# A change to a kernel

A Trainium2 kernel in Tile. Each change is traced through the code before it is run; then its result is given, and at the end why.

## The inputs

From the reference program:

~~~python
D_MODEL = 1024
BATCH = 1
SEQ = 256
DEPTH = 1
CHUNK = 64
QBLOCK = 128
SB_HEADS = 8
SB_HEAD_DIM = 64
SB_WIDTH = SB_HEADS * SB_HEAD_DIM
HG_HEADS = 8
HG_KDIM = 64
HG_VDIM = 64
HG_WIDTH = HG_HEADS * HG_KDIM
HG_VWIDTH = HG_HEADS * HG_VDIM
N_BRANCHES = 2
N_GROUPS = 4
EXPERTS_PER_GROUP = 4
N_EXPERTS = N_GROUPS * EXPERTS_PER_GROUP
TOP_K_INNER = 2
D_EXPERT = 512
IN_COLS = 3 * SB_WIDTH + 2 * HG_WIDTH + 2 * HG_VWIDTH + N_BRANCHES * D_MODEL
EPS = 1e-6
kernel_name = 'hybrid_stickbreak_hgrn2_hmoe'
_drawn_inputs = setup_inputs
def setup_inputs(seed: int = 0) -> dict:
    key = jax.random.key(seed)
    ks = jax.random.split(key, 17)
    f32 = jnp.float32
    def nrm(k, shape, scale):
        return jax.random.normal(k, shape, f32) * scale
    return {
        'x': nrm(ks[0], (BATCH, SEQ, D_MODEL), 1.0),
        'ln1_g': 1.0 + nrm(ks[1], (DEPTH, D_MODEL), 0.02),
        'w_in': nrm(ks[2], (DEPTH, D_MODEL, IN_COLS), D_MODEL ** -0.5),
        'w_branch_sb': nrm(ks[3], (DEPTH, SB_WIDTH, D_MODEL), SB_WIDTH ** -0.5),
        'w_branch_hg': nrm(ks[4], (DEPTH, HG_VWIDTH, D_MODEL), HG_VWIDTH ** -0.5),
        'hg_norm_g': 1.0 + nrm(ks[5], (DEPTH, HG_VWIDTH), 0.02),
        'hg_lb_logits': nrm(ks[6], (DEPTH + 1, HG_WIDTH), 0.1),
        'w_out': nrm(ks[7], (DEPTH, D_MODEL, D_MODEL), D_MODEL ** -0.5),
        'ln2_g': 1.0 + nrm(ks[8], (DEPTH, D_MODEL), 0.02),
        'w_router_group': nrm(ks[9], (DEPTH, D_MODEL, N_GROUPS), D_MODEL ** -0.5),
        'b_router_group': nrm(ks[10], (DEPTH, N_GROUPS), 0.01),
        'w_router_expert': nrm(ks[11], (DEPTH, D_MODEL, N_EXPERTS), D_MODEL ** -0.5),
        'b_router_expert': nrm(ks[12], (DEPTH, N_EXPERTS), 0.01),
        'w_exp_gate': nrm(ks[13], (DEPTH, N_EXPERTS, D_MODEL, D_EXPERT), D_MODEL ** -0.5),
        'w_exp_up': nrm(ks[14], (DEPTH, N_EXPERTS, D_MODEL, D_EXPERT), D_MODEL ** -0.5),
        'w_exp_down': nrm(ks[15], (DEPTH, N_EXPERTS, D_EXPERT, D_MODEL), D_EXPERT ** -0.5),
        'final_g': 1.0 + nrm(ks[16], (D_MODEL,), 0.02),
    }
def setup_inputs(seed=0):
    import zlib
    import numpy as np
    out = dict(_drawn_inputs(seed))
    spreads = {}
    factors = {'hg_norm_g': 5.07,
     'hg_lb_logits': 3.515,
     'ln2_g': 3.441,
     'b_router_group': 5.835,
     'b_router_expert': 6.584,
     'final_g': 2.864}
    for name, (base, spread) in spreads.items():
        noise = np.random.default_rng([zlib.crc32(name.encode()), seed]).standard_normal(out[name].shape)
        drawn = base * np.exp(spread * noise) if base else spread * noise
        out[name] = __import__('jax').numpy.asarray(drawn.astype(out[name].dtype))
    for name, factor in factors.items():
        out[name] = (out[name] * factor).astype(out[name].dtype)
    return out
~~~

## The kernel

This version passes the check below. Parts that the changes do not touch are left out, as marked.

~~~python
import contextlib
from contextlib import ExitStack
import concourse.bass as bass
import concourse.tile as tile
from concourse import mybir
from concourse.masks import make_identity
from concourse._compat import with_exitstack
F32 = mybir.dt.float32
F32R = mybir.dt.float32r
BF16 = mybir.dt.bfloat16
I32 = mybir.dt.int32
AF = mybir.ActivationFunctionType
ALU = mybir.AluOpType
AX = mybir.AxisListType
PSUM = bass.MemoryType.PSUM
P = 128
NTOK = 256
D = 1024
KT = D // P
NE = 16
DE = 512
CAP = 64
EPS = 1e-6
THRESH = CAP
@with_exitstack
def hybrid_kernel(ctx: ExitStack, tc: tile.TileContext, x, ln1_g, w_in, w_bsb, w_bhg, hg_norm_g,
                  hg_lb, w_out, ln2_g, w_rg, b_rg, w_re, b_re, w_gate, w_up, w_down, final_g, out):
    nc = tc.nc
    cp = ctx.enter_context(tc.tile_pool(name="cp", bufs=1))
    bp = ctx.enter_context(tc.tile_pool(name="bp", bufs=1, reuse_waits="tile"))
    ps = ctx.enter_context(tc.tile_pool(name="ps", bufs=1, space=PSUM, reuse_waits="tile"))
    x, ln1_g, w_in, w_bsb, w_bhg = x[0], ln1_g[0], w_in[0], w_bsb[0], w_bhg[0]
    hg_norm_g, w_out, ln2_g = hg_norm_g[0], w_out[0], ln2_g[0]
    w_rg, b_rg, w_re, b_re = w_rg[0], b_rg[0], w_re[0], b_re[0]
    w_gate, w_up, w_down = w_gate[0], w_up[0], w_down[0]
# ... lines 36 to 38 left out
    def nosync(ins, after):
        tc.add_manual_dep(ins, after.name, mybir.DependencyInfo(
            mybir.DependencyClass.NoSync, mybir.DependencyReason.DATA), reason="table order")
    def act_set(name):
        ld = nc.scalar.preload_act_table_set(name).ins
        for i in special + barrier:
            nosync(ld, i)
        special.clear()
        barrier[:] = [ld]
    def act(out_, in_, func, **kw):
        i = nc.scalar.activation(out_, in_, func, **kw)
        if func in (AF.Exp, AF.Ln, AF.Sigmoid, AF.Silu):
            for b in barrier:
                nosync(i.ins, b)
            special.append(i.ins)
        return i
    EXPLN, SIGM, SILU = "natural_log_exp_and_others", "sigmoid_and_others", "silu_and_others"
    ctx.enter_context(tc.manual_schedule(engines={mybir.EngineType.PE}))
    def blk(tag, shape, dt=F32, name=None):
        return bp.tile([P] + list(shape), dt, name=name or tag, tag=tag)
    x2 = blk("x", [2, D], name="x2")
    xv = x.rearrange("(t p) d -> p t d", p=P)
    for c0 in (0, 512):
        nc.sync.dma_start(x2[:, :, c0:c0 + 512], xv[:, :, c0:c0 + 512])
    rowt = blk("w0", [6, P], name="rowt")
    rowa, rows = rowt[0:8, 0], rowt[0:20, 1]
    nc.scalar.dma_start(rowa, ln1_g.rearrange("(k p) -> k p", p=P))
    act_set(EXPLN)
    nc.scalar.dma_start(rows[0:8], hg_lb.rearrange("r (k p) -> (r k) p", p=P))
    nc.scalar.dma_start(rows[8:12], hg_norm_g.rearrange("(k p) -> k p", p=P))
    nc.scalar.dma_start(rows[12:20], ln2_g.rearrange("(k p) -> k p", p=P))
    row4 = rowt[:, 2:6].rearrange("p a b -> p (a b)")
    nc.scalar.dma_start(row4[0:2], ln2_g.rearrange("(k c) -> k c", c=512))
    ident = cp.tile([P, P], F32, name="ident")
    make_identity(nc, ident)
    epst = cp.tile([P, 1], F32, name="epst")
    nc.vector.memset(epst, EPS)
    LV = [1, 2, 4, 8, 16, 32, 64]
# ... lines 77 to 79 left out
    tro = cp.tile([P, 2, P], F32R, name="tro")
# ... lines 81 to 85 left out
    for c0 in (0, 256):
# ... lines 87 to 98 left out
    def level_masks(after):
        nosync(nc.gpsimd.memset(lmask, 1.0).ins, after)
        for i, B in enumerate(LV):
            mv = lmask[:, i].rearrange("p (n b) -> p n b", b=B)
            n = 64 // B
            nc.gpsimd.affine_select(mv, mv, [[-2 * B, n], [0, B]], ALU.is_ge, 0.0, base=0,
                                    channel_multiplier=1)
            nc.gpsimd.affine_select(mv, mv, [[2 * B, n], [0, B]], ALU.is_ge, 0.0, base=B - 1,
                                    channel_multiplier=-1)
    iota1 = cp.tile([P, CAP], F32, name="iota1")
    nc.gpsimd.iota(iota1, [[1, CAP]], base=512, channel_multiplier=0,
                   allow_small_or_imprecise_dtypes=True)
    trib = cp.tile([P, P], BF16, name="trib")
    nc.gpsimd.memset(trib, 1.0)
    nc.gpsimd.affine_select(trib, trib, [[1, P]], ALU.is_ge, 0.0, base=0, channel_multiplier=-1)
    nc.gpsimd.affine_select(trib, trib, [[-1, P]], ALU.not_equal, 512.0, base=0, channel_multiplier=1)
    oneb = cp.tile([P, P], BF16, name="oneb")
    nc.vector.memset(oneb, 1.0)
    ltri = cp.tile([P, 4, 4], F32, name="ltri")
    nc.gpsimd.memset(ltri, 1.0)
    nc.gpsimd.affine_select(ltri, ltri, [[1, 4], [-1, 4]], ALU.is_gt, 0.0, base=0, channel_multiplier=0)
    def warm(n, tag):
        pw = ps.tile([P, P], F32, name="warm%d" % warm.n, tag=tag)
        warm.n += 1
        for i in range(n):
            nc.tensor.matmul(pw, ident, ident, start=True, stop=True)
    warm.n = 0
    warm(5, "A1")
    pts = [ps.tile([P, 2, NTOK], F32, name="pt%d" % k2, tag=["B0", "B1", "C0", "C1"][k2]) for k2 in range(4)]
    def x_tr(k):
        for t in range(2):
            nc.tensor.transpose(pts[k // 2][:, k % 2, t * P:(t + 1) * P], x2[:, t, k * P:(k + 1) * P], ident)
    g1c = cp.tile([P, 8], F32, name="g1c")
    cols = cp.tile([P, 28], F32, name="cols")
    pcol = ps.tile([P, 32], F32, name="pcol", tag="D0")
    nc.tensor.transpose(pcol[:, 0:8], rowa, ident[:8, :8])
    marks = {"g1c": nc.vector.tensor_copy(g1c, pcol[:, 0:8]).ins}
    warm(2, "A1")
    for k in range(KT):
        x_tr(k)
    def rms_scale(dst, ss, n, nm):
        v = cp.tile(list(ss.shape), F32, name="v_" + nm)
        y = cp.tile(list(ss.shape), F32, name="y_" + nm)
        act(y, ss, AF.Ln, bias=epst, scale=1.0 / n)
        marks["half"] = nc.vector.tensor_scalar(v, ss, -0.5 / n, -0.5 * EPS, ALU.mult, ALU.add).ins
        marks["exp"] = act(y, y, AF.Exp, scale=-0.5).ins
        nc.vector.tensor_scalar(v, y, y, v, ALU.mult, ALU.mult)
        nc.vector.tensor_scalar(dst, v, 1.5, y, ALU.add, ALU.mult)
    ring = ["r%d" % i for i in range(3)]
    state = {"n": 0, "tags": list(ring)}
    def load(src, shape, tag=None, parts=1):
        tags = state["tags"]
        load.n += 1
        if tag is None:
            tag = tags[state["n"] % len(tags)]
            state["n"] += 1
        w = blk(tag, shape, name="wt%d" % load.n)
        if parts == 1:
            nc.sync.dma_start(w, src)
        return w
    load.n = 0
    def split(raw, shape, k, pieces=1, pool=()):
        split.n += 1
        h = blk("sh%d" % (split.n % 2), shape, F32R, name="h%s" % k)
        l = blk("sl%d" % (split.n % 2), shape, F32R, name="l%s" % k)
        n = shape[0] // pieces
        for i in range(pieces):
            sl = slice(i * n, i * n + n)
            marks["split"] = act(h[:, sl], raw[:, sl], AF.Copy).ins
            low = (nc.gpsimd if i in pool else nc.vector).tensor_sub(l[:, sl], raw[:, sl], h[:, sl].bitcast(F32))
        marks["low"] = low.ins
        return h, l
    split.n = 0
    def mm3(dst, pairs):
        n = len(pairs)
        for i, ((ah, al), (bh, bl)) in enumerate(pairs):
            nc.tensor.matmul(dst, ah, bh, start=i == 0, stop=False)
            nc.tensor.matmul(dst, ah, bl, start=False, stop=False)
            nc.tensor.matmul(dst, al, bh, start=False, stop=i == n - 1)
    wv = w_in.rearrange("(k p) c -> p k c", p=P)
    COLS = [8, 9, 6, 7, 12, 13, 0, 2, 1, 3]
    WIDE = [4, 10, 14, 16, 18, 20]
    NCH = len(COLS)
    NUN = NCH + 2 * len(WIDE)
    chunks = {}
    def pre(n):
        if NCH <= n < NUN:
            c, kh = WIDE[(n - NCH) // 2], (n - NCH) % 2
            raw = load(wv[:, 4 * kh:4 * kh + 4, c * 256:c * 256 + 512], [4, 512])
            chunks[n] = split(raw, [4, 512], "p%d_%d" % (c, kh), pieces=2)
        elif n < NCH:
            c = COLS[n]
            raw = load(wv[:, :, c * 256:(c + 1) * 256], [KT, 256], parts=2 if n == 1 else 1)
            for k in (0, 4) if n == 1 else ():
                nc.sync.dma_start(raw[:, k:k + 4], wv[:, k:k + 4, c * 256:(c + 1) * 256])
            chunks[n] = split(raw, [KT, 256], "p%d" % c, pieces=2)
    hTH = blk("tH", [KT, NTOK], F32R, "hTH")
    hTL = blk("tL", [KT, NTOK], F32R, "hTL")
    xn = blk("m0", [2, D], name="xn")
    ss1 = cp.tile([P, 2], F32, name="ss1")
    ssp = cp.tile([P, 2, 2], F32, name="ssp")
    fac = cst[:, 1344:1600]
    def first():
        raw = load(None, [KT, 256], parts=4)
        c = COLS[0] * 256
        h = blk("sh1", [KT, 256], F32R, name="hfirst")
        l = blk("sl1", [KT, 256], F32R, name="lfirst")
        for i in range(4):
            nc.sync.dma_start(raw[:, 2 * i:2 * i + 2], wv[:, 2 * i:2 * i + 2, c:c + 256])
        prev = {}
        def then(key, i):
            if key in prev:
                nosync(i.ins, prev[key])
            prev[key] = i.ins
            return i.ins
        def gh(k):
            marks["hT"] = then("act", act(hTH[:, k], pts[k // 2][:, k % 2], AF.Copy, scale=g1c[:, k:k + 1]))
        def gl(k):
            marks["hL"] = then("dve", nc.vector.scalar_tensor_tensor(
                hTL[:, k], pts[k // 2][:, k % 2], g1c[:, k:k + 1], hTH[:, k].bitcast(F32), ALU.mult, ALU.subtract))
        def wh(i):
            sl = slice(2 * i, 2 * i + 2)
            if i < 1:
                then("dve", nc.vector.tensor_copy(h[:, sl], raw[:, sl]))
            else:
                marks["split"] = then("act", act(h[:, sl], raw[:, sl], AF.Copy))
        def wl(i):
            sl = slice(2 * i, 2 * i + 2)
            eng, key = (nc.vector, "dve") if i == 2 else (nc.gpsimd, "pool")
            return then(key, eng.tensor_sub(l[:, sl], raw[:, sl], h[:, sl].bitcast(F32)))
        def sq(t, c0):
            y, s = x2[:, t, c0:c0 + 512], ssp[:, c0 // 512, t:t + 1]
            if t:
                then("dve", nc.vector.scalar_tensor_tensor(xn[:, t, c0:c0 + 512], y, 1.0, y, ALU.mult, ALU.mult,
                                                           accum_out=s))
            else:
                then("act", act(xn[:, t, c0:c0 + 512], y, AF.Square, accum_out=s))
        prev["dve"] = marks["g1c"]
        sq(0, 0)
        sq(1, 0)
        for k in range(6):
            gh(k)
            if k < 2:
                gl(k)
            if k == 0:
                wh(0)
            if k == 4:
                wh(1)
        wl(0)
        wl(1)
        wh(2)
        gh(6)
        gh(7)
        wh(3)
        for k in range(2, KT):
            gl(k)
        marks["low"] = wl(3)
        wl(2)
        sq(0, 512)
        sq(1, 512)
        marks["hT"], marks["wl"] = prev["act"], prev["dve"]
        level_masks(marks["low"])
        chunks[0] = h, l
        split.n = 1
    first()
    def factors():
        with tc.issue_after(marks["hT"]), tc.issue_after(marks["wl"]), tc.high_priority():
            nc.vector.tensor_add(ss1, ssp[:, 0], ssp[:, 1])
            for t in range(2):
                rms_scale(ss1[:, t:t + 1], ss1[:, t:t + 1], D, "n1%d" % t)
            for t in range(2):
                marks["dg"] = nc.vector.tensor_scalar(xn[:, 0, t * P:t * P + P], ident, ss1[:, t:t + 1], -1.0,
                                                      ALU.mult, ALU.mult).ins
    def spread():
        pf = ps.tile([P, NTOK], F32, name="pf", tag="D1")
        for t in range(2):
            nc.tensor.matmul(pf[:, t * P:t * P + P], negone, xn[:, 0, t * P:t * P + P], start=True, stop=True)
        nc.vector.tensor_copy(fac, pf)
    factors()
    facb = fac[:, None, :].to_broadcast([P, 2, NTOK])
    gsb = blk("gs", [2, D], name="gsb")
    ghg = blk("gh", [2, D], name="ghg")
    qkT = blk("m0", [2, 4, NTOK], name="qkT")
    vv = blk("m1", [2, 2, 512], name="vv")
    QZ = blk("m2", [4, 2, NTOK], name="QZ")
# ... lines 284 to 287 left out
    qk0 = esg[:, 0]
    with tc.issue_after(marks["low"]):
        nc.gpsimd.memset(QZ, 0.0)
    qs = blk("m5", [4, NTOK], name="qs")
    ngc, g2c = cols[:, 8:12], cols[:, 12:20]
    g2p = cols[:, 20:28].rearrange("p (r k) -> p k r", k=2)
    lb = cp.tile([P, 4], F32, name="lb")
    oml = cp.tile([P, 4], F32, name="oml")
    def vectors():
        pcol = ps.tile([P, 32], F32, name="pcol2", tag="D0")
        nc.tensor.transpose(pcol[:, 0:20], rows, ident[:20, :20])
        for r in range(4):
            nc.tensor.transpose(pcol[:, 20 + 2 * r:22 + 2 * r], row4[0:2, r::4], ident[:2, :2])
        nc.vector.tensor_copy(cols, pcol[:, 0:28])
        lbm = cp.tile([P, 4], F32, name="lbm")
        nc.vector.tensor_max(lbm, cols[:, 0:4], cols[:, 4:8])
        lbe = cp.tile([P, 2, 4], F32, name="lbe")
# ... lines 305 to 309 left out
        nc.vector.tensor_mul(lb, lbe[:, 0], lbm)
        nc.vector.tensor_scalar(oml, lb, -1.0, 1.0, ALU.mult, ALU.add)
        nc.vector.tensor_scalar_mul(ngc, ngc, -0.5)
    pps = {}
    def wide(n, t):
        g, kh = (n - NCH) // 2, (n - NCH) % 2
        wh, wl = chunks[n]
        if kh == 0:
            pps[g, t] = ps.tile([P, 512], F32, name="pv%d_%d" % (g, t), tag="A%d" % t)
        pp = pps[g, t]
        sl = slice(t * P, (t + 1) * P)
        for k in range(4):
            hh, hl = hTH[:, 4 * kh + k, sl], hTL[:, 4 * kh + k, sl]
            nc.tensor.matmul(pp, hh, wh[:, k], start=kh == k == 0, stop=False)
            nc.tensor.matmul(pp, hh, wl[:, k], start=False, stop=False)
            nc.tensor.matmul(pp, hl, wh[:, k], start=False, stop=kh == 1 and k == 3)
        return pp
    def half(n, m):
        wh, wl = chunks[n]
        if m == 0:
            pps[n] = ps.tile([P, 2, 256], F32, name="pp%d" % n, tag="%s%d" % ("B" if n in (2, 3) else "A", n % 2))
        pp = pps[n]
        if n == 0:
            part = ((wh, hTH), (wh, hTL), (wl, hTH))
            todo = [(0, 0), (0, 1), (1, 0), (1, 1), (0, 2), (0, 3), (1, 2), (1, 3), (2, 0), (2, 1), (0, 4), (0, 5),
                    (1, 4), (1, 5), (2, 2), (2, 3), (0, 6), (0, 7), (1, 6), (1, 7), (2, 6), (2, 7), (2, 4), (2, 5)]
            for i, k in todo if m == 0 else ():
                w, h = part[i]
                for j in range(2):
                    nc.tensor.matmul(pp[:, j], w[:, k, j * P:j * P + P], h[:, k], start=(i, k, j) == (0, 0, 0),
                                     stop=(i, k) == todo[-1], skip_group_check=True)
            return pp
        sl = slice(m * P, (m + 1) * P)
        if n == 1:
            for k0 in (0, 4):
                for i, (w, h) in enumerate(((wh, hTH), (wh, hTL), (wl, hTH))):
                    for k in range(k0, k0 + 4):
                        nc.tensor.matmul(pp[:, m], w[:, k, sl], h[:, k], start=i == k == 0, stop=i == 2 and k == KT - 1)
            return pp
        mm3(pp[:, m], [((wh[:, k, sl], wl[:, k, sl]), (hTH[:, k], hTL[:, k])) for k in range(KT)])
        return pp
    def ev_f(i, pp):
        sl = slice(2 * i, 2 * i + 2)
        nc.vector.tensor_mul(fE[:, sl], pp, facb)
        act(fE[:, sl], fE[:, sl], AF.Sigmoid)
        for j in range(2 * i, 2 * i + 2):
            nc.vector.tensor_scalar(fE[:, j], fE[:, j], oml[:, j:j + 1], lb[:, j:j + 1], ALU.mult, ALU.add)
        nc.vector.tensor_scalar(kS[:, sl], fE[:, sl], -1.0, 1.0, ALU.mult, ALU.add)
    def ev_q(i, pp):
        sl = slice(2 * i, 2 * i + 2)
        nc.vector.tensor_mul(qk0[:, sl], pp, facb)
        act(qs[:, sl], qk0[:, sl], AF.Sigmoid)
        nc.vector.tensor_mul(qs[:, sl], qs[:, sl], qk0[:, sl])
        nc.gpsimd.tensor_mul(qk0[:, sl], qs[:, sl], kS[:, sl])
        for h in range(2):
            r = slice(h * 64, h * 64 + 64)
            nc.vector.tensor_mul(QZ[r, sl, h], qs[r, sl], fE[r, sl])
    def ev_g(i, pp):
        sl = slice(2 * i, 2 * i + 2)
        gq = qs[:, sl]
        nc.vector.tensor_mul(gq, pp, facb)
        act(sgt[:, sl], gq, AF.Sigmoid)
        for j in range(2):
            nc.vector.scalar_tensor_tensor(sgt[:, 2 * i + j], gq[:, j], ngc[:, 2 * i + j:2 * i + j + 1],
                                           sgt[:, 2 * i + j], ALU.mult, ALU.mult)
# ... lines 375 to 377 left out
    dg = cp.tile([P, 2, 8], F32, name="dg")
    E = {1: fE.rearrange("p a n -> p (a n)")}
    ebuf = m7[:, 1]
    def diag():
        pd = ps.tile([P, 2, 4, 2], F32, name="pd", tag="C0")
        for t in range(2):
            for hp in range(4):
                nc.tensor.matmul(pd[:, t, hp], qk0[:, hp, t * P:(t + 1) * P], bone2, start=True, stop=True)
        nc.vector.tensor_copy(dg, pd.rearrange("p t a b -> p t (a b)"))
        for t in range(2):
            nc.gpsimd.tensor_mul(at[:, t], ident[:, None, :].to_broadcast([P, 8, P]),
                                 dg[:, t, :, None].to_broadcast([P, 8, P]))
    def level(i):
        B = LV[i]
        n = 64 // B
        for t in range(2):
            pl = ps.tile([P, 4, 2, 64], F32, name="pl%d_%d" % (i, t), tag="C%d" % t)
# ... lines 395 to 416 left out
    def cross():
        for g in range(2):
            pl = ps.tile([P, 2, 2, P], F32, name="px%d" % g, tag="C%d" % g)
            for j in range(2):
                hp = 2 * g + j
                nc.tensor.matmul(pl[:, j], kS[:, hp, 0:P], QZ[:, hp, :, P:256], start=True, stop=True)
            nc.vector.tensor_copy(ax[:, 4 * g:4 * g + 4], pl.rearrange("p a h n -> p (a h) n"))
# ... lines 424 to 427 left out
    def hg_o(g):
        po = pos[g] = ps.tile([P, 2, NTOK], F32, name="po%d" % g, tag="C%d" % g)
# ... lines 430 to 441 left out
    def hg_m(g):
        s = slice(2 * g, 2 * g + 2)
        pm = ps.tile([P, 2, NTOK], F32, name="pm%d" % g, tag="B%d" % g)
# ... lines 445 to 457 left out
    def hg_y(g):
        s = slice(2 * g, 2 * g + 2)
        yhg, o = yhgs[0], osb[:, 0, s]
        act(yhg[0][:, s], o, AF.Copy)
        marks["dve"] = nc.vector.tensor_sub(yhg[1][:, s], o, yhg[0][:, s].bitcast(F32)).ins
    wks, us, zs = {}, {}, {}
    def sb_z(hp):
        wk = wks[hp] = blk("w%d" % (hp % 2), [2, 2, 384], name="sbw%d" % hp)
        us[hp] = [blk("yh" + "ab"[h], [2, 384], F32R, name="sbu%d%d" % (hp, h)) for h in range(2)]
        for h in range(2):
            zs[hp, h] = ps.tile([P, 384], F32, name="z%d_%d" % (hp, h), tag="B%d" % h)
        for k0, q0, c0 in ((0, 0, 0), (P, P, 256)):
# ... lines 470 to 485 left out
    def sb_t(hp):
        for h in range(2):
            z = zs[hp, h]
            for i in range(2):
                u = us[hp][h][:, i]
                nc.tensor.matmul(z, trir, u, start=False, stop=False, skip_group_check=True)
                nc.tensor.matmul(z[:, 128:256], oner, u[:, 256:384], start=False, stop=i == 1,
                                 skip_group_check=True)
        for h in range(2):
            a, z = wks[hp][:, h, 1], zs[hp, h]
# ... lines 496 to 499 left out
    def sb_av(hp):
        py = ps.tile([P, NTOK], F32, name="py%d" % hp, tag="D%d" % (hp % 2))
        for kt, q0, c0, st in ((0, 0, 0, True), (1, P, 256, False)):
            for h in range(2):
                hd = 2 * hp + h
                nc.tensor.matmul(py[h * 64:h * 64 + 64, q0:256], vv[:, 0, kt, hd * 64:hd * 64 + 64],
                                 wks[hp][:, h, 1, c0:c0 + 256 - q0], start=st, stop=not st,
                                 skip_group_check=True)
        act(ysb[:, 0, hp], py, AF.Copy)
        nc.vector.tensor_sub(ysb[:, 1, hp], py, ysb[:, 0, hp].bitcast(F32))
    tasks = {(0, 0): [vectors], (1, 0): [spread, lambda: ev_f(0, pps[0])], (4, 1): [diag], (5, 0): [lambda: level(0)], (6, 0): [lambda: level(1)], (7, 0): [lambda: level(2)],
             (8, 0): [lambda: sb_z(0)], (8, 1): [lambda: level(3)], (9, 0): [lambda: sb_t(0)],
             (9, 1): [lambda: level(4)], (10, 0): [lambda: sb_z(1)], (10, 1): [lambda: level(5)],
             (11, 0): [lambda: sb_t(1)], (11, 1): [lambda: level(6)],
             (12, 0): [lambda: sb_av(0), lambda: sb_av(1), lambda: sb_z(2)], (12, 1): [cross], (13, 0): [lambda: sb_t(2)],
             (13, 1): [lambda: sb_z(3)], (14, 0): [lambda: sb_av(2)], (14, 1): [lambda: sb_t(3)],
             (15, 0): [lambda: hg_o(0)], (15, 1): [lambda: sb_av(3), lambda: hg_o(1)],
             (16, 0): [lambda: hg_m(0)], (16, 1): [lambda: hg_m(1)],
             (18, 1): [lambda: hg_y(0)], (19, 1): [lambda: hg_y(1)]}
    SIG0 = 18
    for n in range(NUN):
        if n == 0:
            with tc.issue_after(marks["hT"]), tc.issue_after(marks["half"]):
                pre(1)
        else:
            with tc.issue_after(marks["exp"]), tc.issue_after(marks["dg"]):
                pre(n + 1)
        if n == 6:
            act_set(EXPLN)
        if n == SIG0:
            act_set(SIGM)
        if n >= SIG0:
            c, t = divmod(n - SIG0, 2)
            gq = gsb[:, t, 512 * c:512 * c + 512]
            act(gq, gq, AF.Sigmoid)
        for m in range(2):
            if n >= NCH:
# ... lines 537 to 540 left out
                elif g < 2:
                    nc.vector.tensor_scalar_mul(vv[:, g, m], pp, ss1[:, m:m + 1])
                else:
                    gt = gsb if g < 4 else ghg
                    act(gt[:, m, 512 * (g % 2):512 * (g % 2) + 512], pp, AF.Copy if n < SIG0 else AF.Sigmoid,
                        scale=ss1[:, m:m + 1])
            else:
                pp = half(n, m)
            if m == 1 and n < NCH:
                i = n % 2
                if n == 0:
                    act_set(SIGM)
                if n < 2:
                    if n:
# ... lines 555 to 557 left out
                elif n < 6:
                    ev_g(i, pp)
                else:
                    sl = slice(2 * (n // 8), 2 * (n // 8) + 2)
                    if i == 0:
# ... lines 563 to 569 left out
    wr = cp.tile([P, KT, 20], F32, name="wr")
    br = cp.tile([P, 20], F32, name="br")
# ... lines 572 to 583 left out
    V = nc.vector
    def pre2(n):
# ... lines 586 to 588 left out
        elif n < 8:
# ... lines 590 to 593 left out
            if n == 7:
                h = blk("ys", [4, 512], F32R, "ho3")
                l = [blk(tg, [2, 512], F32R, "lo3" + tg) for tg in ("yha", "yhb")]
                def part(i):
                    sl = slice(2 * i, 2 * i + 2)
                    act(h[:, sl], raw[:, sl], AF.Copy)
                    nc.gpsimd.tensor_sub(l[i], raw[:, sl], h[:, sl].bitcast(F32))
# ... lines 601 to 608 left out
    def project(n, t):
        b = n // 2
        y = ([ysb[:, 0], ysb[:, 1]], yhgs[0])[b]
        wh, wl = post[n]
        pb = ps.tile([P, 512], F32, name="pb%d_%d" % (n, t), tag="A%d" % t)
        sl = slice(t * P, t * P + P)
        for k in range(4):
            nc.tensor.matmul(pb, y[0][:, k, sl], wh[:, k], start=k == 0, stop=False)
            nc.tensor.matmul(pb, y[0][:, k, sl], wl[:, k], start=False, stop=False)
            nc.tensor.matmul(pb, y[1][:, k, sl], wh[:, k], start=False, stop=k == 3)
        return pb
    def merge(n, t, pb):
        b, c = divmod(n, 2)
        cs = slice(512 * c, 512 * c + 512)
        gt = (gsb, ghg)[b][:, t, cs]
        V.tensor_mul(gt, gt, pb)
        if b == 1:
            marks["mg"] = V.tensor_add(gt, gt, gsb[:, t, cs]).ins
    ptm = {}
    def m_tr(c, t):
        for k in range(4):
            if t == 0 and k % 2 == 0:
                ptm[c, k // 2] = ps.tile([P, 2, NTOK], F32, name="ptm%d%d" % (c, k // 2), tag="BC"[c] + str(k // 2))
            nc.tensor.transpose(ptm[c, k // 2][:, k % 2, t * P:t * P + P],
                                ghg[:, t, (4 * c + k) * P:(4 * c + k) * P + P], ident)
    def m_split(c):
        for k2 in range(2):
            s = slice(4 * c + 2 * k2, 4 * c + 2 * k2 + 2)
            marks["mH"] = act(mH[:, s], ptm[c, k2], AF.Copy).ins
            marks["mL"] = V.tensor_sub(mL[:, s], ptm[c, k2], mH[:, s].bitcast(F32)).ins
# ... lines 639 to 652 left out
    plg = ps.tile([P, 2, 32], F32, name="plg", tag="D0")
    ss2 = cp.tile([P, 2, 4], F32, name="ss2")
    xta = cp.tile([P, 2, P], F32, name="xta")
    xH = blk("gs", [2, D], F32R, "xH")
    xL = blk("gh", [2, D], F32R, "xL")
    def small(name, shape, dt=F32):
        return cp.tile([P] + shape, dt, name=name)
    def o_tr(c, t, tag="D1", dst=xta):
        ptr = ps.tile([P, 2, P], F32, name="ptr%d%d" % (c, t), tag=tag)
        for j in range(2):
            nc.tensor.transpose(ptr[:, j], x2[:, t, c * 256 + j * P:c * 256 + j * P + P], ident)
        with tc.high_priority():
            marks["tr"] = V.tensor_copy(dst, ptr).ins
    def o_lg(c, t, src=xta):
        for j in range(2):
            nc.tensor.matmul(plg[:, t, 0:20], src[:, j], wr[:, 2 * c + j],
                             start=(c == 0 and j == 0 and t == 0), stop=(c == 3 and j == 1),
                             skip_group_check=True)
    def o_add(t, c0, c1, pp):
        return V.tensor_add(x2[:, t, c0:c1], x2[:, t, c0:c1], pp).ins
    def o_sq(i, t, c0, c1):
        return act(xL[:, t, c0:c1], x2[:, t, c0:c1], AF.Square, accum_out=ss2[:, t, i:i + 1]).ins
    def rows4(xx, t, c0, c1):
        k = c0 // 512 * 512
        return xx[:, t, k:k + 512].rearrange("q (r p) -> q r p", r=4)[:, :, (c0 - k) // 4:(c1 - k) // 4]
    def chan4(t, c0, c1):
        return x2[:, t, c0:c1].rearrange("q (p r) -> q r p", r=4)
    def o_h(t, c0, c1):
        act(rows4(xH, t, c0, c1), chan4(t, c0, c1), AF.Copy)
    def o_l(t, c0, c1, eng=nc.gpsimd):
        eng.tensor_sub(rows4(xL, t, c0, c1), chan4(t, c0, c1), rows4(xH, t, c0, c1).bitcast(F32))
    def o_ev(i, t, c0, c1, pp):
        o_add(t, c0, c1, pp)
        o_sq(i, t, c0, c1)
        o_h(t, c0, c1)
        o_l(t, c0, c1)
# ... lines 689 to 696 left out
    prks = []
    def onehot(q, t, pos=None):
        pos = posm[:, t] if pos is None else pos
        return V.tensor_tensor(Sr[:, t * 256:t * 256 + 256].rearrange("p (e c) -> p e c", e=4),
                        iota1[:, None, :].to_broadcast([P, 4, CAP]),
                        pos[:, 4 * q:4 * q + 4, None].to_broadcast([P, 4, CAP]), ALU.is_equal).ins
    def rms_last(dst, ss, b):
        eng = V
        y, w = b[:, 2:3], b[:, 3:4]
        act(y, ss, AF.Ln, bias=b[:, 0:1], scale=1.0 / D)
        eng.tensor_scalar(w, ss, -0.5 / D, b[:, 1:2], ALU.mult, ALU.add)
        last = act(y, y, AF.Exp, scale=-0.5).ins
        eng.tensor_scalar(w, y, y, w, ALU.mult, ALU.mult)
        marks["rms"] = eng.tensor_scalar(dst, w, 1.5, y, ALU.add, ALU.mult).ins
        return last
    def rms_first(b, ss):
        V.tensor_scalar(b[:, 0:1], ss, 1.0 / D, EPS, ALU.mult, ALU.add)
        V.tensor_scalar_mul(b[:, 1:2], b[:, 0:1], -0.5)
    def rms_second(b, ss):
        i = V.tensor_scalar(b[:, 0:1], ss, 1.0 / D, b[:, 0:1], ALU.mult, ALU.add).ins
        return i, V.tensor_scalar_mul(b[:, 1:2], b[:, 0:1], -0.5).ins
    def route_rms(t, i, ss):
        rms_last(sc[:, t:t + 1], ss, sb3[:, t])
    def route_pre(t):
        rms_first(sb3[:, t], ss2[:, t, 0:1])
# ... lines 722 to 735 left out
    def route_pos(t):
        if t == 0:
            prks.append(ps.tile([P, 3, NE], F32, name="prk", tag="C1"))
        prk = prks[0]
        if t == 0:
            nc.tensor.matmul(prk[:, 0], trib, self_[:, 0], start=True, stop=True)
        else:
            nc.tensor.matmul(prk[:, 1], oneb, self_[:, 0], start=True, stop=False)
            nc.tensor.matmul(prk[:, 1], trib, self_[:, 1], start=False, stop=True)
    def keep_pos(t):
        return V.tensor_copy(posm[:, t], prks[0][:, t]).ins
    def gather0(t, ks=range(KT)):
        for k in ks:
            for i, xx in enumerate((xH, xL)):
                nc.tensor.matmul(pgs[k // 2][:, k % 2], xx[:, t, k * P:k * P + P],
                                 Sr[:, t * 256:t * 256 + 256],
                                 start=(t == 0 and i == 0 and k % 2 == 0), stop=(t == 1 and i == 1),
                                 skip_group_check=True)
    act_set(EXPLN)
    pq = {}
    def o_mm(n, t, ks=range(4)):
        kh, c = divmod(n - 4, 2)
        wh, wl = post[n]
        if kh == 0 and ks[0] == 0:
            pq[c, t] = ps.tile([P, 512], F32, name="pq%d%d" % (c, t), tag="AB"[c] + str(t))
        sl = slice(t * P, t * P + P)
        for k in ks:
            a, b = mH[:, 4 * kh + k, sl], mL[:, 4 * kh + k, sl]
            nc.tensor.matmul(pq[c, t], a, wh[k], start=kh == k == 0, stop=False)
            nc.tensor.matmul(pq[c, t], a, wl[k], start=False, stop=False)
            nc.tensor.matmul(pq[c, t], b, wh[k], start=False, stop=kh == 1 and k == 3)
# ... lines 767 to 787 left out
    todo = {(6, 0): [(o_tr, 0, 0)], (6, 1): [(o_lg, 0, 0), (o_tr, 1, 0)], (6, 2): [(o_lg, 1, 0), (o_tr, 2, 0)],
            (6, 3): [(o_lg, 2, 0), (o_tr, 3, 0)], (7, 0): [(o_lg, 3, 0)],
            (7, 1): [(o_tr, 0, 1), (route_rank, 0)], (7, 2): [(o_lg, 0, 1), (o_tr, 1, 1)], (7, 3): [(o_lg, 1, 1), (route_pos, 0)]}
# ... lines 791 to 803 left out
    pgs = [ps.tile([P, 2, 256], F32, name="pg0_%d" % k2, tag=["A0", "C0", "B0", "A1"][k2]) for k2 in range(4)]
    PYT = ["B1", "D1", "D0", "C1"]
    py = {}
    def residual(i):
        t, dh = divmod(i, 2)
        py[i] = ps.tile([P, 512], F32, name="py_%d" % i, tag=PYT[i])
        for j, xx in enumerate((xH, xL)):
            nc.tensor.matmul(py[i], idr,
                             xx[:, t, 512 * dh:512 * dh + 512].rearrange("q (r p) -> q p r", r=4),
                             start=j == 0, stop=False, skip_group_check=True)
    def queue(*ins):
        for i0, i1 in zip(ins, ins[1:]):
            nosync(i1, i0)
# ... lines 817 to 872 left out
    NP = NE // 2
    wts = {}
    def load_gu(p):
        for nm, w in (("g", w_gate), ("u", w_up)):
            for kh in range(2):
                for j in range(2):
                    wts[nm, p, j, kh] = load(
                        w[2 * p + j].rearrange("(k p r) f -> p k r f", p=P, r=4)[:, kh], [4, DE],
                        tag="x" if (nm, p, j, kh) == ("u", 0, 1, 1) else None)
# ... lines 882 to 908 left out
    def wtile():
        wtile.n += 1
        return ("C0", "B0")[wtile.n % 2]
    wtile.n = 0
    def gather(q):
# ... lines 914 to 917 left out
        for k2 in range(KT // 2):
            pg = pgs[k2] if q == 0 else ps.tile([P, 2, 256], F32, name="pg%d_%d" % (q, k2), tag=wtile())
# ... lines 920 to 935 left out
    def prep(p):
        pw = ps.tile([P, 512], F32, name="pw%d" % p, tag=wtile())
        sv = [Sq[:, t * 256 + (p % 2) * P:t * 256 + (p % 2) * P + P] for t in range(2)]
        for t in range(2):
            nc.tensor.matmul(pw[:, 256:259], sv[t], caug[:, t, p], start=t == 0, stop=t == 1)
        for t in range(2):
            nc.tensor.transpose(pw[:, t * P:t * P + P], sv[t], ident)
        for j in range(2):
            V.tensor_copy(cwall[j * 64:j * 64 + 64, p, 0:1], pw[j * 64:j * 64 + 64, 256 + j:257 + j])
        V.tensor_copy(cwall[:, p, 1:2], pw[:, 258:259])
        act(STa[:, p % 2], pw[:, 0:256], AF.Copy)
    def gateup(p, nm):
        pt = ps.tile([P, DE], F32, name="p%s%d" % (nm, p), tag="A0" if nm == "g" else "A1")
        xg = xgs[p // 2][:, :, (p % 2) * P:(p % 2) * P + P]
        for k in range(KT):
            for j in range(2):
                nc.tensor.matmul(pt[j * 64:j * 64 + 64], xg[:, k, j * 64:j * 64 + 64],
                                 wts[nm, p, j, k // 4][:, k % 4], start=k == 0, stop=k == KT - 1)
        return pt
    def mid(p, pgt, put):
        act(abuf, pgt, AF.Silu, scale=cwall[:, p, 1:2])
        V.scalar_tensor_tensor(abuf, put, cwall[:, p, 1:2], abuf, ALU.mult, ALU.mult)
        pT = ps.tile([P, 4, P], F32, name="pT%d" % p, tag=wtile())
        for f in range(4):
            nc.tensor.transpose(pT[:, f], abuf[:, f // 2 * 256 + f % 2:f // 2 * 256 + 256:2], ident)
        V.tensor_copy(aT_, pT)
    def down(p, c0, c1, between=None):
        pd = ps.tile([P, c1 - c0], F32, name="pd%d_%d" % (p, c0), tag=wtile())
        dh, o = c0 // 512, c0 // 512 * 512
        for f in range(4):
            if f == 2 and between:
                between()
            for j in range(2):
                nc.tensor.matmul(pd[j * 64:j * 64 + 64], aT_[:, f, j * 64:j * 64 + 64],
                                 wts["d", p, j, dh][:, f // 2, f % 2, c0 - o:c1 - o], start=f == 0, stop=f == 3)
        return pd
    def down_rows(p):
        pds = [ps.tile([P, 512], F32, name="pd%d_%d" % (p, c), tag=wtile()) for c in range(2)]
        for f in range(4):
            for c in range(2):
                for j in range(2):
                    nc.tensor.matmul(pds[c][j * 64:j * 64 + 64], aT_[:, f, j * 64:j * 64 + 64],
                                     wts["d", p, j, f // 2][:, f % 2, 512 * c:512 * c + 512],
                                     start=f == 0, stop=f == 3)
        return pds
    def weigh(p, pd, yh, c0, c1):
        act(yh[:, 0, c0:c1], pd, AF.Copy, scale=cwall[:, p, 0:1])
        V.scalar_tensor_tensor(yh[:, 1, c0:c1], pd, cwall[:, p, 0:1], yh[:, 0, c0:c1].bitcast(F32),
                               ALU.mult, ALU.subtract)
    def total(t, c0, c1):
        return py[2 * t + c0 // 512][:, c0 % 512:c0 % 512 + c1 - c0]
    def scatter(p, yh, c0, c1):
        for t in range(2):
            for hl in range(2):
                nc.tensor.matmul(total(t, c0, c1), STa[:, p % 2, t * P:t * P + P], yh[:, hl, c0:c1],
                                 start=False, stop=False, skip_group_check=True)
    gf = {}
    def load_gain():
        gf["g"] = blk("tH", [2, D], name="gfin")
        nc.sync.dma_start(gf["g"][:, 0], final_g.unsqueeze(0).to_broadcast([P, D]))
# ... lines 996 to 1026 left out
    sq = blk("w0", [2, D], name="sq")
# ... lines 1028 to 1031 left out
    PARTS = [(0, 512), (512, 768), (768, 1024)]
    def fin_sq(t, i, src):
        c0, c1 = PARTS[i]
        y, s = src(t, c0, c1), ss3[:, t, i:i + 1]
        if (t, i) == (1, 2):
            z = sq[:, t, c0:c1]
            V.tensor_copy(z, y)
            return V.scalar_tensor_tensor(junk[:, t, c0:c1], z, 1.0, z, ALU.mult, ALU.mult, accum_out=s)
        return act(junk[:, t, c0:c1], y, AF.Square, accum_out=s)
    def fin_mul(t, i, src):
        c0, c1 = PARTS[i]
        i = V.tensor_mul(sq[:, t, c0:c1], src(t, c0, c1), gf["g"][:, 0, c0:c1]).ins
        if marks.get("mul"):
            nosync(i, marks["mul"])
        marks["mul"] = i
    def fin_first():
        i = V.tensor_add(ss3[:, :, 3], ss3[:, :, 0], ss3[:, :, 1]).ins
        if marks.get("mul"):
            nosync(i, marks["mul"])
        for t in range(2):
            rms_first(rb3[:, t], ss3[:, t, 3:4])
# ... lines 1053 to 1084 left out
        act(ylast, pd, AF.Copy, scale=cwall[:, p, 0:1])
# ... lines 1086 to 1092 left out
    with tc.If(over > THRESH):
# ... lines 1094 to 1104 left out
        for k in range(KT):
            pt = ps.tile([P, NTOK], F32, name="dpt%d" % k, tag="A%d" % (k % 2))
# ... lines 1107 to 1112 left out
        for e in range(NE):
# ... lines 1114 to 1118 left out
            for nm in "gu":
                for t in range(2):
                    pgu[nm, t] = ps.tile([P, DE], F32, name="d%s%d%d" % (nm, e, t),
# ... lines 1122 to 1130 left out
            for t in range(2):
                act(ad[:, t], pgu["g", t], AF.Silu)
                V.tensor_mul(ad[:, t], ad[:, t], pgu["u", t])
                pT = ps.tile([P, 4, P], F32, name="dT%d%d" % (e, t), tag="C%d" % t)
# ... lines 1135 to 1137 left out
            for dh in range(2):
                ds = slice(512 * dh, 512 * dh + 512)
                wdn = load(w_down[e].rearrange("(k p) d -> p k d", p=P)[:, :, ds], [4, 512])
                for t in range(2):
                    pd = ps.tile([P, 512], F32, name="dd%d%d%d" % (e, dh, t), tag="D%d" % t)
# ... lines 1143 to 1145 left out
        def whole(t, c0, c1):
            return yd[:, t, c0:c1]
# ... lines 1148 to 1154 left out
_INS = ['x', 'ln1_g', 'w_in', 'w_branch_sb', 'w_branch_hg', 'hg_norm_g', 'hg_lb_logits', 'w_out', 'ln2_g',
        'w_router_group', 'b_router_group', 'w_router_expert', 'b_router_expert',
        'w_exp_gate', 'w_exp_up', 'w_exp_down', 'final_g']
_OUTS = [((1, 256, 1024), 'float32')]
def kernel(**inputs):
# ... lines 1160 to 1166 left out
    for name in _INS:
        a = _np.ascontiguousarray(inputs[name])
        arrays[f"in_{name}_dram"] = a
        args.append(nc.dram_tensor(f"in_{name}_dram", a.shape, _mybir.dt.from_np(a.dtype), kind="ExternalInput").ap())
    for i, (shape, dtype) in enumerate(_OUTS):
        dt = _mybir.dt.from_np(_np.dtype(dtype))
        args.append(nc.dram_tensor(f"out_{i}_dram", shape, dt, kind="ExternalOutput").ap())
# ... lines 1174 to 1179 left out
~~~

## The check

Each version is built for the chip and then run in the instruction-level simulator with its race detector on. The run must end, and the outputs must be finite and agree with the reference within bounds. A version can fail by a data race, a semaphore race, a deadlock, NaN or inf, wrong values, a read of memory that it has not written, or a refusal by the build. The simulator fills memory that was never written with NaN and refuses most reads of bytes that still belong to an earlier tile. Tile gives a tile its slot at its first write; tiles of one tag take their slots in the order in which the code first writes them, while other ready work may be reordered; a deadlock over slots is found when the kernel is built. The race detector takes semaphore waits and drains, with what follows from them, as order. Queue order serves between TensorE's matmuls and transposes, except in the row-tile case below; on another engine it does not order a compute instruction's write after an earlier compute instruction's read, whatever the distance. It also counts as data races, when nothing orders them, two engines on one PSUM bank and 32-partition quadrant, reads included; two matmuls from different row tiles of one tiling mode into one bank and quadrant; and two Pool instructions in which different Q7 cores both read or both write the same 16 partitions, the cores being counted from each operand's start partition. A wait on an engine's compute instruction covers its earlier compute instructions. Most reads of SBUF or PSUM bytes last written under another tensor's name are refused, padding included.

## Change 1, to the kernel above

~~~diff
--- before.py
+++ after.py
@@ -58,17 +58,27 @@
         return bp.tile([P] + list(shape), dt, name=name or tag, tag=tag)
     x2 = blk("x", [2, D], name="x2")
     xv = x.rearrange("(t p) d -> p t d", p=P)
+    raw0 = blk("r0", [KT, 256], name="wt0")
+    raw1 = blk("r1", [KT, 256], name="wt1")
+    rowt = blk("w0", [6, P], name="rowt")
+    rowa, rows = rowt[0:8, 0], rowt[0:20, 1]
+    row4 = rowt[:, 2:6].rearrange("p a b -> p (a b)")
+    nc.scalar.dma_start(rowa, ln1_g.rearrange("(k p) -> k p", p=P))
+    act_set(EXPLN)
+    wv = w_in.rearrange("(k p) c -> p k c", p=P)
+    COLS = [8, 9, 6, 7, 12, 13, 0, 2, 1, 3]
+    def early(raw, c, k, n):
+        nc.sync.dma_start(raw[:, k:k + n], wv[:, k:k + n, COLS[c] * 256:(COLS[c] + 1) * 256])
     for c0 in (0, 512):
         nc.sync.dma_start(x2[:, :, c0:c0 + 512], xv[:, :, c0:c0 + 512])
-    rowt = blk("w0", [6, P], name="rowt")
-    rowa, rows = rowt[0:8, 0], rowt[0:20, 1]
-    nc.scalar.dma_start(rowa, ln1_g.rearrange("(k p) -> k p", p=P))
-    act_set(EXPLN)
-    nc.scalar.dma_start(rows[0:8], hg_lb.rearrange("r (k p) -> (r k) p", p=P))
-    nc.scalar.dma_start(rows[8:12], hg_norm_g.rearrange("(k p) -> k p", p=P))
-    nc.scalar.dma_start(rows[12:20], ln2_g.rearrange("(k p) -> k p", p=P))
-    row4 = rowt[:, 2:6].rearrange("p a b -> p (a b)")
-    nc.scalar.dma_start(row4[0:2], ln2_g.rearrange("(k c) -> k c", c=512))
+        for k in (c0 // 128, c0 // 128 + 2):
+            early(raw0, 0, k, 2)
+    for k in (0, 4):
+        early(raw1, 1, k, 4)
+    nc.sync.dma_start(rows[0:8], hg_lb.rearrange("r (k p) -> (r k) p", p=P))
+    nc.sync.dma_start(rows[8:12], hg_norm_g.rearrange("(k p) -> k p", p=P))
+    nc.sync.dma_start(rows[12:20], ln2_g.rearrange("(k p) -> k p", p=P))
+    nc.sync.dma_start(row4[0:2], ln2_g.rearrange("(k c) -> k c", c=512))
     ident = cp.tile([P, P], F32, name="ident")
     make_identity(nc, ident)
     epst = cp.tile([P, 1], F32, name="epst")
@@ -133,8 +143,7 @@
     pcol = ps.tile([P, 32], F32, name="pcol", tag="D0")
     nc.tensor.transpose(pcol[:, 0:8], rowa, ident[:8, :8])
     marks = {"g1c": nc.vector.tensor_copy(g1c, pcol[:, 0:8]).ins}
-    warm(2, "A1")
-    for k in range(KT):
+    for k in range(4):
         x_tr(k)
     def rms_scale(dst, ss, n, nm):
         v = cp.tile(list(ss.shape), F32, name="v_" + nm)
@@ -145,7 +154,7 @@
         nc.vector.tensor_scalar(v, y, y, v, ALU.mult, ALU.mult)
         nc.vector.tensor_scalar(dst, v, 1.5, y, ALU.add, ALU.mult)
     ring = ["r%d" % i for i in range(3)]
-    state = {"n": 0, "tags": list(ring)}
+    state = {"n": 2, "tags": list(ring)}
     def load(src, shape, tag=None, parts=1):
         tags = state["tags"]
         load.n += 1
@@ -175,8 +184,6 @@
             nc.tensor.matmul(dst, ah, bh, start=i == 0, stop=False)
             nc.tensor.matmul(dst, ah, bl, start=False, stop=False)
             nc.tensor.matmul(dst, al, bh, start=False, stop=i == n - 1)
-    wv = w_in.rearrange("(k p) c -> p k c", p=P)
-    COLS = [8, 9, 6, 7, 12, 13, 0, 2, 1, 3]
     WIDE = [4, 10, 14, 16, 18, 20]
     NCH = len(COLS)
     NUN = NCH + 2 * len(WIDE)
@@ -188,9 +195,7 @@
             chunks[n] = split(raw, [4, 512], "p%d_%d" % (c, kh), pieces=2)
         elif n < NCH:
             c = COLS[n]
-            raw = load(wv[:, :, c * 256:(c + 1) * 256], [KT, 256], parts=2 if n == 1 else 1)
-            for k in (0, 4) if n == 1 else ():
-                nc.sync.dma_start(raw[:, k:k + 4], wv[:, k:k + 4, c * 256:(c + 1) * 256])
+            raw = load(wv[:, :, c * 256:(c + 1) * 256], [KT, 256])
             chunks[n] = split(raw, [KT, 256], "p%d" % c, pieces=2)
     hTH = blk("tH", [KT, NTOK], F32R, "hTH")
     hTL = blk("tL", [KT, NTOK], F32R, "hTL")
@@ -198,13 +203,13 @@
     ss1 = cp.tile([P, 2], F32, name="ss1")
     ssp = cp.tile([P, 2, 2], F32, name="ssp")
     fac = cst[:, 1344:1600]
+    pps = {}
     def first():
-        raw = load(None, [KT, 256], parts=4)
-        c = COLS[0] * 256
+        raw = raw0
         h = blk("sh1", [KT, 256], F32R, name="hfirst")
         l = blk("sl1", [KT, 256], F32R, name="lfirst")
-        for i in range(4):
-            nc.sync.dma_start(raw[:, 2 * i:2 * i + 2], wv[:, 2 * i:2 * i + 2, c:c + 256])
+        h1 = blk("sh0", [KT, 256], F32R, name="hsecond")
+        l1 = blk("sl0", [KT, 256], F32R, name="lsecond")
         prev = {}
         def then(key, i):
             if key in prev:
@@ -224,7 +229,7 @@
                 marks["split"] = then("act", act(h[:, sl], raw[:, sl], AF.Copy))
         def wl(i):
             sl = slice(2 * i, 2 * i + 2)
-            eng, key = (nc.vector, "dve") if i == 2 else (nc.gpsimd, "pool")
+            eng, key = (nc.vector, "dve") if i == 3 else (nc.gpsimd, "pool")
             return then(key, eng.tensor_sub(l[:, sl], raw[:, sl], h[:, sl].bitcast(F32)))
         def sq(t, c0):
             y, s = x2[:, t, c0:c0 + 512], ssp[:, c0 // 512, t:t + 1]
@@ -233,33 +238,74 @@
                                                            accum_out=s))
             else:
                 then("act", act(xn[:, t, c0:c0 + 512], y, AF.Square, accum_out=s))
+        def second(i):
+            sl = slice(4 * i, 4 * i + 4)
+            then("act", act(h1[:, sl], raw1[:, sl], AF.Copy))
+        def second_low(i):
+            sl = slice(4 * i, 4 * i + 4)
+            then("dve", nc.vector.tensor_sub(l1[:, sl], raw1[:, sl], h1[:, sl].bitcast(F32)))
+        pp = pps[0] = ps.tile([P, 2, 256], F32, name="pp0", tag="A0")
+        part = ((h, hTH), (h, hTL), (l, hTH))
+        def mm(i, *ks):
+            w, hh = part[i]
+            for k in ks:
+                for j in range(2):
+                    nc.tensor.matmul(pp[:, j], w[:, k, j * P:j * P + P], hh[:, k], start=i == k == j == 0,
+                                     stop=i == 2 and k == KT - 1, skip_group_check=True)
         prev["dve"] = marks["g1c"]
+        wh(0)
+        gh(0)
+        gh(1)
+        wl(0)
+        wh(1)
+        wl(1)
+        gl(0)
+        gl(1)
+        sq(1, 0)
+        mm(0, 0, 1)
+        mm(1, 0, 1)
+        gh(2)
+        gh(3)
+        mm(0, 2, 3)
+        x_tr(4)
+        x_tr(5)
+        gl(2)
+        gl(3)
         sq(0, 0)
-        sq(1, 0)
-        for k in range(6):
-            gh(k)
-            if k < 2:
-                gl(k)
-            if k == 0:
-                wh(0)
-            if k == 4:
-                wh(1)
-        wl(0)
-        wl(1)
+        mm(2, 0, 1)
+        mm(1, 2, 3)
+        x_tr(6)
+        x_tr(7)
+        mm(2, 2, 3)
+        gh(4)
+        gh(5)
         wh(2)
+        marks["low"] = wl(2)
+        gl(4)
+        gl(5)
+        mm(0, 4, 5)
+        mm(1, 4, 5)
         gh(6)
         gh(7)
         wh(3)
-        for k in range(2, KT):
-            gl(k)
-        marks["low"] = wl(3)
-        wl(2)
+        gl(6)
+        gl(7)
+        mm(2, 4, 5)
+        mm(0, 6, 7)
+        mm(1, 6, 7)
+        wl(3)
+        mm(2, 6, 7)
+        sq(1, 512)
+        second(0)
+        second_low(0)
         sq(0, 512)
-        sq(1, 512)
+        second(1)
         marks["hT"], marks["wl"] = prev["act"], prev["dve"]
+        marks["rest1"] = lambda: second_low(1)
         level_masks(marks["low"])
         chunks[0] = h, l
-        split.n = 1
+        chunks[1] = h1, l1
+        split.n = 2
     first()
     def factors():
         with tc.issue_after(marks["hT"]), tc.issue_after(marks["wl"]), tc.high_priority():
@@ -310,7 +356,6 @@
         nc.vector.tensor_mul(lb, lbe[:, 0], lbm)
         nc.vector.tensor_scalar(oml, lb, -1.0, 1.0, ALU.mult, ALU.add)
         nc.vector.tensor_scalar_mul(ngc, ngc, -0.5)
-    pps = {}
     def wide(n, t):
         g, kh = (n - NCH) // 2, (n - NCH) % 2
         wh, wl = chunks[n]
@@ -326,25 +371,18 @@
         return pp
     def half(n, m):
         wh, wl = chunks[n]
+        if n == 0:
+            return pps[0]
         if m == 0:
             pps[n] = ps.tile([P, 2, 256], F32, name="pp%d" % n, tag="%s%d" % ("B" if n in (2, 3) else "A", n % 2))
         pp = pps[n]
-        if n == 0:
-            part = ((wh, hTH), (wh, hTL), (wl, hTH))
-            todo = [(0, 0), (0, 1), (1, 0), (1, 1), (0, 2), (0, 3), (1, 2), (1, 3), (2, 0), (2, 1), (0, 4), (0, 5),
-                    (1, 4), (1, 5), (2, 2), (2, 3), (0, 6), (0, 7), (1, 6), (1, 7), (2, 6), (2, 7), (2, 4), (2, 5)]
-            for i, k in todo if m == 0 else ():
-                w, h = part[i]
-                for j in range(2):
-                    nc.tensor.matmul(pp[:, j], w[:, k, j * P:j * P + P], h[:, k], start=(i, k, j) == (0, 0, 0),
-                                     stop=(i, k) == todo[-1], skip_group_check=True)
-            return pp
         sl = slice(m * P, (m + 1) * P)
         if n == 1:
-            for k0 in (0, 4):
-                for i, (w, h) in enumerate(((wh, hTH), (wh, hTL), (wl, hTH))):
-                    for k in range(k0, k0 + 4):
-                        nc.tensor.matmul(pp[:, m], w[:, k, sl], h[:, k], start=i == k == 0, stop=i == 2 and k == KT - 1)
+            for i, (w, h) in enumerate(((wh, hTH), (wh, hTL), (wl, hTH))):
+                for k in range(4 * m, 4 * m + 4):
+                    for j in range(2):
+                        nc.tensor.matmul(pp[:, j], w[:, k, j * P:j * P + P], h[:, k], start=m == i == k == j == 0,
+                                         stop=i == 2 and k == KT - 1, skip_group_check=True)
             return pp
         mm3(pp[:, m], [((wh[:, k, sl], wl[:, k, sl]), (hTH[:, k], hTL[:, k])) for k in range(KT)])
         return pp
@@ -519,8 +557,8 @@
     SIG0 = 18
     for n in range(NUN):
         if n == 0:
-            with tc.issue_after(marks["hT"]), tc.issue_after(marks["half"]):
-                pre(1)
+            with tc.issue_after(marks["dg"]):
+                marks["rest1"]()
         else:
             with tc.issue_after(marks["exp"]), tc.issue_after(marks["dg"]):
                 pre(n + 1)
~~~

### Trace

1. The diff, hunk by hunk.
- Hunk 1: `raw0` (tag r0) and `raw1` (tag r1), each [128, 8, 256] fp32, are loaded early in pieces; four small DMAs into `rowt` move from the scalar to the sync queue; `wv` and `COLS` move up.
- Hunk 2: `warm(2, "A1")` goes; only `x_tr(0..3)` (tags B0, B1) stay.
- Hunk 3: ring counter starts at 2.
- Hunks 4, 5: old definitions go; `pre` loses its n == 1 case.
- Hunk 6: `pps` moves up; `h1` (sh0) and `l1` (sl0) are new in `first`.
- Hunk 7: the VectorE piece of `wl` is 3, not 2.
- Hunk 8: `pp0` (A0) is accumulated inside `first`; `x_tr(4..7)` (C0, C1) move in; `split.n = 2`.
- Hunks 9, 10: `half(0)` returns `pps[0]`; `half(1, m)` splits by k into A1.
- Hunk 11: n == 0 runs `second_low(1)`.

2. Do the early loads cover the tiles? c0 = 0 gives k = 0, 2; c0 = 512 gives k = 4, 6; each n = 2, so rows 0..7 of `raw0`, columns 2048:2304 (`COLS[0] = 8`). `raw1` gets k = 0 and 4 with n = 4, columns 2304:2560. Both match the removed DMAs. The moved `rowt` DMAs have the same operands and dtype, and plain copies on the sync queue are already what `x2` uses.

3. Ring tags. Before, `first` took r0, `pre(1)` r1, `pre(2)` r2. Now the first `load` is `pre(2)` with `state["n"] = 2`, tag r2, then r0, r1: the same sequence. `load.n` now starts at 1 for `pre(2)`, so its name is "wt1", the name of `raw1`. Tags differ (r2, r1), so the bytes differ. `lbe`-style fixed names give no hint, and the Trainium skill does not say how a repeated tile name is treated; this stays open as a build risk. The printed code has `pcol` renamed "pcol2" for its second tile, which shows care for unique names but no rule.

4. Split tags. `split` increments first. Before: `split.n = 1`, `pre(1)` made 2 (sh0, sl0), `pre(2)` made 3 (sh1). Now `h1`, `l1` sit on sh0, sl0 and `pre(2)` makes 3, sh1 and sl1. These wait for the release of `hfirst` and `lfirst`, whose last readers are the `mm` matmuls, which depend on nothing from `pre(2)`.

5. Is each operand written before its read in `first`?
- `wh(0)` writes h[0:2]; `gh(0)`, `gh(1)` read `pts[0]`, written by `x_tr(0)`, `x_tr(1)`. `wl(0)`, `wh(1)`, `wl(1)` give l[0:2], h[2:4], l[2:4].
- `mm(0, 0, 1)` and `mm(1, 0, 1)` follow `gl(0)`, `gl(1)`. `mm(0, 2, 3)` follows `gh(2)`, `gh(3)`. `mm(2, 0, 1)` needs l[0:2]; `mm(1, 2, 3)` follows `gl(2)`, `gl(3)`; `mm(2, 2, 3)` needs l[2:4].
- `gh(4)`, `gh(5)` follow `x_tr(4)`, `x_tr(5)`; `wh(2)`, `wl(2)`, `gl(4)`, `gl(5)` precede `mm(0, 4, 5)`, `mm(1, 4, 5)`, `mm(2, 4, 5)`.
- `gh(6)`, `gh(7)` follow `x_tr(6)`, `x_tr(7)`; `wh(3)` precedes `mm(0, 6, 7)`; `wl(3)` precedes `mm(2, 6, 7)`.
All 24 pairs (i, k) occur once. All four `sq` calls fill `ssp`.

6. Accumulation in A0. `pp0` is 2 × 256 fp32 = 2048 bytes, one bank. `start=i == k == j == 0` is true only for the first matmul of `mm(0, 0, 1)`. The Trainium skill, page "PSUM — Partial Sum Buffer", says that a first matmul clears the written-bits of its whole bank and only that bank, and that a later matmul without the flag overwrites where the bit is clear. So j = 1, k = 0 overwrites columns 256:512, and the other 46 add. The interleaved `x_tr(4..7)` write C0 and C1, other banks, and leave A0's bits alone. `mm(2, 6, 7)` is last and carries `stop` at k = 7.

7. Accumulation in A1. m = 0 runs k = 0..3, m = 1 runs k = 4..7, both j each time. `start=m == i == k == j == 0` fires once. Between the halves run the tasks (1, 0): `spread` writes D1, and `ev_f(0, pps[0])` reads A0. Nothing starts in A1. The evacuation sits under `if m == 1 and n < NCH`, after all 48 matmuls; its lines are left out. m = 0 reads l1[0:4] from `second_low(0)`; m = 1 reads l1[4:8] from `second_low(1)`, traced at n == 0, before n == 1.

8. Bank sharing between engines. `gh` (ScalarE) and `gl` (VectorE) both read one `pts` bank, and TensorE writes it. Both writes of each bank precede both reads in the code: `x_tr(4)`, `x_tr(5)` before `gh(4)`. All accesses are within one tile and traced by Tile, which puts waits between same-bank pairs of two engines. The code order for `pts[0]` is `gh(0)`, `gh(1)`, `gl(0)`, `gl(1)`, and `gl(1)` also depends on `gh(1)` through `hTH[:, 1]`.

9. Do the manual edges close a cycle? `then` points each instruction at an earlier traced one on its engine, and `issue_after(marks["dg"])` points `second_low(1)` at the earlier `factors()`. TensorE runs in code order. Slots: A0, C0, C1, sh0, sl0, r0, r1 have no earlier printed tenant. `pp1` follows the remaining `warm(5, "A1")` tile. `xn` on m0 is released after `spread`, unchanged. `pre(2)` on ScalarE waits for `mm(1, 6, 7)` to free sh1, which needs `wh(3)`, `gl(7)`, both traced earlier and chained before `marks["exp"]`. No cycle appears.

10. Pool neighbours. `wl(0)`, `wl(1)`, `wl(2)` run on GpSimd with SBUF operands starting at partition 0 over 128 partitions, so each core keeps its own 16; they write disjoint rows of `l`. `level_masks` and `memset(QZ)` follow `wl(2)` now instead of `wl(3)` and touch other tiles.

11. Removed waits. `warm(2, "A1")` produced nothing that is read. The removed `pre(1)` set `marks["split"]` and `marks["low"]`; both are still set in `first`. `second` uses `AF.Copy`, which the skill page "ScalarE: Activation LUTs" lists in every table set. Tags and shapes are the same, so space does not grow.

12. Weighing. Coverage, write-before-read, flags and slot order all close on printed lines. The riskiest new access is the two-call accumulation into `pp1`, closed by `start=m == i == k == j == 0` together with tasks (1, 0) staying out of A1. The open point is the repeated name "wt1", which could bring a build refusal; nothing printed makes it one. The forecast is a pass.

Verdict before the run: it passes the check (chance of passing: 74 in 100).

### Result

The version passed the check. It also gave the right result on a Trainium2 chip.

## Why change 1 passed

A near version read memory that it had not written, or went out of bounds:

~~~text
RuntimeError: Attempt to read data for psum tensor pt2_128 (id: 4) accessed memory that's uninitialized
~~~

From that version to this one (the hunks that bear on the fault; 6 others are left out):

~~~diff
--- before.py
+++ after.py
@@ -254,9 +263,19 @@
         gl(1)
         sq(1, 0)
+        mm(0, 0, 1)
+        mm(1, 0, 1)
         gh(2)
         gh(3)
+        mm(0, 2, 3)
+        x_tr(4)
+        x_tr(5)
         gl(2)
         gl(3)
         sq(0, 0)
+        mm(2, 0, 1)
+        mm(1, 2, 3)
+        x_tr(6)
+        x_tr(7)
+        mm(2, 2, 3)
         gh(4)
         gh(5)
@@ -348,21 +372,9 @@
     def half(n, m):
         wh, wl = chunks[n]
+        if n == 0:
+            return pps[0]
         if m == 0:
             pps[n] = ps.tile([P, 2, 256], F32, name="pp%d" % n, tag="%s%d" % ("B" if n in (2, 3) else "A", n % 2))
         pp = pps[n]
-        if n == 0:
-            part = ((wh, hTH), (wh, hTL), (wl, hTH))
-            todo = [(0, 0), (0, 1), (1, 0), (1, 1), (0, 2), (0, 3), 4, 5, (2, 0), (2, 1), (1, 2), (1, 3), 6, 7, (2, 2),
-                    (2, 3)] + [(i, k) for k0 in (4, 6) for i in range(3) for k in (k0, k0 + 1)]
-            for step in todo if m == 0 else ():
-                if isinstance(step, int):
-                    x_tr(step)
-                    continue
-                i, k = step
-                w, h = part[i]
-                for j in range(2):
-                    nc.tensor.matmul(pp[:, j], w[:, k, j * P:j * P + P], h[:, k], start=(i, k, j) == (0, 0, 0),
-                                     stop=(i, k) == todo[-1], skip_group_check=True)
-            return pp
         sl = slice(m * P, (m + 1) * P)
         if n == 1:
~~~

The fragile place is the delayed transposes. The opening loop is now `for k in range(4): x_tr(k)`, which fills only `pt0` and `pt1`. `pt2` and `pt3` (tags C0, C1) are filled by later calls, and `gh(k)` and `gl(k)` read `pts[k // 2][:, k % 2]`.

The deciding rule comes from the code and the message: Tile takes a read's dependence from writes already traced, so the write must stand before the read in the code. Here `x_tr(4)` and `x_tr(5)` stand inside `first` ahead of `gh(4)`, and `x_tr(6)` and `x_tr(7)` ahead of `gh(6)`.

The near version issued them by `x_tr(step)` inside `half`, under `if n == 0`, which is traced after `first()` has finished. `gh(4)` then had no earlier writer of `pts[2]`, and the message reports an uninitialized read of `pt2_128`. It does not name the instruction; `gh(4)` is the likely reader, being the first in the code to touch that tile. On a chip that read would likely return old PSUM contents into `hTH` (not run): the Trainium skill, page "PSUM — Partial Sum Buffer", says PSUM data persists from the previous kernel.

The original kernel was protected by `for k in range(KT): x_tr(k)` before `first()`.

The trace in hindsight. Step 5 decided it by placing `x_tr(4)` to `x_tr(7)` before `gh(4)` and `gh(6)`. Step 12 ranked the `pp1` accumulation as riskiest, while the near run failed on the transpose order.

Step 4 is false in "whose last readers are the `mm` matmuls": `hfirst` is last read in code order by `wl(3)` on VectorE, after `mm(1, 6, 7)`. Step 9 omits the same reader. No cycle follows, since `wl(3)` is chained before `marks["wl"]`.

Step 7 placed the tasks (1, 0) between the halves, which rests on left-out lines; their banks, D1 and A0, are printed.

The result settles step 3's doubt: the repeated name "wt1" was not refused.

To carry over. When transposes that fill PSUM tiles are moved later to interleave with matmuls, list each tile's first reader and confirm that the filling call is traced before it, following the order in which the helper functions are called.
